# Re-spacing of SBUF buffers across the projection, routing and expert phases: base gap, interleaved weight-split buffers, merged small statistics, one added wait

A Trainium2 kernel in raw Bass, reviewed for correctness before it was run.

## The reference

~~~python
import jax, jax.numpy as jnp
from jax import lax
import numpy as np
D_MODEL = 1024
BATCH = 1
SEQ = 2048
DEPTH = 1
GRID_W = 64
CTX_LEN = 256
D_MIX = D_MODEL
D_CONF = D_MIX // 4
D_SC = D_MIX // 4
GLA_HEADS = 4
GLA_DK = D_MIX // 4 // GLA_HEADS
GLA_DV = D_MIX // 2 // GLA_HEADS
GLA_RANK = 16
GLA_TAU = 16.0
GLA_CHUNK = 32
CONF_K = 31
SC_K = 3
N_EXPERTS = 16
EC_FACTOR = 2
D_EXPERT = D_MODEL
EPS = 1e-6
CONF_IN = 2 * D_CONF
GLA_QK = GLA_HEADS * GLA_DK
GLA_V = GLA_HEADS * GLA_DV
SC_IN = 3 * D_SC
OFF_Q = CONF_IN
OFF_K = OFF_Q + GLA_QK
OFF_V = OFF_K + GLA_QK
OFF_AF = OFF_V + GLA_V
OFF_AB = OFF_AF + GLA_RANK
OFF_R = OFF_AB + GLA_RANK
OFF_SC = OFF_R + GLA_V
D_IN = OFF_SC + SC_IN
SPLITS = [OFF_Q, OFF_K, OFF_V, OFF_AF, OFF_AB, OFF_R, OFF_SC]
kernel_name = 'hybrid_conformer_gla_shortconv_ec_moe_dit'
def rmsnorm(x, w):
    xf = x.astype(jnp.float32)
    y = xf * lax.rsqrt(jnp.mean(xf * xf, axis=-1, keepdims=True) + EPS)
    return (y * w.astype(jnp.float32)).astype(x.dtype)
def layernorm(x, w, b):
    xf = x.astype(jnp.float32)
    mu = jnp.mean(xf, axis=-1, keepdims=True)
    var = jnp.mean(jnp.square(xf - mu), axis=-1, keepdims=True)
    y = (xf - mu) * lax.rsqrt(var + EPS)
    return (y * w.astype(jnp.float32) + b.astype(jnp.float32)).astype(x.dtype)
def modulate(h, shift, scale):
    return h * (1 + scale) + shift
def depthwise_conv(u, w, b):
    K, C = w.shape
    out = lax.conv_general_dilated(u, w[:, None, :].astype(u.dtype), window_strides=(1,),
                                   padding=[(K // 2, K // 2)],
                                   dimension_numbers=('NWC', 'WIO', 'NWC'),
                                   feature_group_count=C)
    return out + b.astype(u.dtype)
def conformer_conv(u, w, b, ln_w, ln_b, grid):
    a, gte = jnp.split(u, 2, axis=-1)
    z = a * jax.nn.sigmoid(gte)
    if grid:
        B, L, C = z.shape
        rows = L // GRID_W
        z = depthwise_conv(z.reshape(B * rows, GRID_W, C), w, b).reshape(B, L, C)
    else:
        z = depthwise_conv(z, w, b)
    return jax.nn.silu(layernorm(z, ln_w, ln_b))
def short_conv(u, w, b):
    bg, cg, xh = jnp.split(u, 3, axis=-1)
    return bg * depthwise_conv(cg * xh, w, b)
def gla_scan(q, k, v, log_a, s0):
    B, H, L, DK = k.shape
    DV = v.shape[-1]
    n = L // GLA_CHUNK
    chunk = lambda t: t.astype(jnp.float32).reshape(B, H, n, GLA_CHUNK, t.shape[-1])
    k_c, v_c, a_c = chunk(k), chunk(v), chunk(log_a)
    b = jnp.cumsum(a_c, axis=3)
    g = b[:, :, :, -1]
    u = jnp.einsum('bhnck,bhncv->bhnkv', k_c * jnp.exp(g[:, :, :, None] - b), v_c)
    def step(s, inp):
        g_n, u_n = inp
        return jnp.exp(g_n)[..., None] * s + u_n, s
    s_fin, s_prev = lax.scan(step, s0.astype(jnp.float32),
                             (jnp.moveaxis(g, 2, 0), jnp.moveaxis(u, 2, 0)))
    if q is None:
        return None, s_fin
    s_prev = jnp.moveaxis(s_prev, 0, 2)
    q_c = chunk(q) * jnp.exp(b)
    k_rel = k_c * jnp.exp(-b)
    scores = jnp.einsum('bhnik,bhnjk->bhnij', q_c, k_rel)
    lower_tri = jnp.tril(jnp.ones((GLA_CHUNK, GLA_CHUNK), dtype=bool))
    scores = jnp.where(lower_tri, scores, 0.0)
    o = (jnp.einsum('bhnij,bhnjv->bhniv', scores, v_c)
         + jnp.einsum('bhnik,bhnkv->bhniv', q_c, s_prev))
    return o.reshape(B, H, L, DV), s_fin
def gla_prepare(q, k, v, af, ab, wa_f, ba_f, wa_b, ba_b):
    B, L, _ = k.shape
    heads = lambda t: t.reshape(B, L, GLA_HEADS, -1).transpose(0, 2, 1, 3)
    decay = lambda z, w, bb: heads(jax.nn.log_sigmoid((z @ w + bb).astype(jnp.float32)) / GLA_TAU)
    qh = None if q is None else heads(q * GLA_DK ** -0.5)
    return qh, heads(k), heads(v), decay(af, wa_f, ba_f), decay(ab, wa_b, ba_b)
def gla_bidirectional(lat, ctx_in):
    flip = lambda t: None if t is None else jnp.flip(t, axis=2)
    ql, kl, vl, alf, alb = lat
    qc, kc, vc, acf, acb = ctx_in
    B, H, _, DK = kl.shape
    zeros = jnp.zeros((B, H, DK, vl.shape[-1]), jnp.float32)
    oc_f, sc_f = gla_scan(qc, kc, vc, acf, zeros)
    oc_b, sc_b = gla_scan(flip(qc), flip(kc), flip(vc), flip(acb), zeros)
    ol_f, _ = gla_scan(ql, kl, vl, alf, sc_f)
    ol_b, _ = gla_scan(flip(ql), flip(kl), flip(vl), flip(alb), sc_b)
    o_lat = ol_f + flip(ol_b)
    o_ctx = None if qc is None else oc_f + flip(oc_b)
    return o_lat, o_ctx
def gla_output(o, r, gn_w):
    B, H, L, DV = o.shape
    o = o.transpose(0, 2, 1, 3)
    o = o * lax.rsqrt(jnp.mean(o * o, axis=-1, keepdims=True) + EPS)
    o = o.reshape(B, L, H * DV) * gn_w.astype(jnp.float32)
    return (o * jax.nn.silu(r.astype(jnp.float32))).astype(r.dtype)
def token_mixer(h, hc, w_in, w_out, conf_dw_w, conf_dw_b, conf_ln_w, conf_ln_b,
                gla_wa_f, gla_ba_f, gla_wa_b, gla_ba_b, gla_gn_w, sc_w, sc_b, ctx_out):
    dec = (gla_wa_f, gla_ba_f, gla_wa_b, gla_ba_b)
    conf_u, q, k, v, af, ab, r, sc_u = jnp.split(h @ w_in, SPLITS, axis=-1)
    if ctx_out:
        c_conf_u, c_q, c_k, c_v, c_af, c_ab, c_r, c_sc_u = jnp.split(hc @ w_in, SPLITS, axis=-1)
    else:
        c_q = None
        c_k, c_v, c_af, c_ab = jnp.split(hc @ w_in[:, OFF_K:OFF_R],
                                         [OFF_V - OFF_K, OFF_AF - OFF_K, OFF_AB - OFF_K], axis=-1)
    o_lat, o_ctx = gla_bidirectional(gla_prepare(q, k, v, af, ab, *dec),
                                     gla_prepare(c_q, c_k, c_v, c_af, c_ab, *dec))
    y = jnp.concatenate([conformer_conv(conf_u, conf_dw_w, conf_dw_b, conf_ln_w, conf_ln_b, True),
                         gla_output(o_lat, r, gla_gn_w),
                         short_conv(sc_u, sc_w, sc_b)], axis=-1) @ w_out
    if not ctx_out:
        return y, None
    yc = jnp.concatenate([conformer_conv(c_conf_u, conf_dw_w, conf_dw_b, conf_ln_w, conf_ln_b, False),
                          gla_output(o_ctx, c_r, gla_gn_w),
                          short_conv(c_sc_u, sc_w, sc_b)], axis=-1) @ w_out
    return y, yc
def expert_choice_ffn(h, router_w, w1, w3, w2):
    B, L, D = h.shape
    cap = EC_FACTOR * L // N_EXPERTS
    aff = jax.nn.softmax(jnp.einsum('bld,de->ble', h, router_w).astype(jnp.float32), axis=-1)
    gate, idx = lax.top_k(jnp.swapaxes(aff, 1, 2), cap)
    bidx = jnp.arange(B)[:, None, None]
    xs = h[bidx, idx]
    hid = jax.nn.silu(jnp.einsum('becd,edf->becf', xs, w1)) * jnp.einsum('becd,edf->becf', xs, w3)
    y = jnp.einsum('becf,efd->becd', hid, w2) * gate[..., None].astype(h.dtype)
    return jnp.zeros_like(h).at[bidx, idx].add(y)
def setup_inputs(seed: int = 0) -> dict:
    key = jax.random.key(seed)
    ks = jax.random.split(key, 32)
    f32 = jnp.float32
    nrm = lambda k, shape, scale: jax.random.normal(k, shape, f32) * scale
    L = DEPTH
    return {
        'x': nrm(ks[0], (BATCH, SEQ, D_MODEL), 1.0),
        'c': nrm(ks[1], (BATCH, D_MODEL), 1.0),
        'ctx': nrm(ks[2], (BATCH, CTX_LEN, D_MODEL), 1.0),
        'c_ctx': nrm(ks[3], (D_MODEL,), 1.0),
        'ada_w': nrm(ks[4], (L, D_MODEL, 6 * D_MODEL), 0.5 * D_MODEL ** -0.5),
        'ada_b': nrm(ks[5], (L, 6 * D_MODEL), 0.02),
        'norm1_w': 1.0 + nrm(ks[6], (L, D_MODEL), 0.02),
        'norm2_w': 1.0 + nrm(ks[7], (L, D_MODEL), 0.02),
        'w_in': nrm(ks[8], (L, D_MODEL, D_IN), D_MODEL ** -0.5),
        'conf_dw_w': nrm(ks[9], (L, CONF_K, D_CONF), CONF_K ** -0.5),
        'conf_dw_b': nrm(ks[10], (L, D_CONF), 0.02),
        'conf_ln_w': 1.0 + nrm(ks[11], (L, D_CONF), 0.02),
        'conf_ln_b': nrm(ks[12], (L, D_CONF), 0.02),
        'gla_wa_f': nrm(ks[13], (L, GLA_RANK, GLA_QK), GLA_RANK ** -0.5),
        'gla_ba_f': nrm(ks[14], (L, GLA_QK), 0.02),
        'gla_wa_b': nrm(ks[15], (L, GLA_RANK, GLA_QK), GLA_RANK ** -0.5),
        'gla_ba_b': nrm(ks[16], (L, GLA_QK), 0.02),
        'gla_gn_w': 1.0 + nrm(ks[17], (L, GLA_V), 0.02),
        'sc_w': nrm(ks[18], (L, SC_K, D_SC), SC_K ** -0.5),
        'sc_b': nrm(ks[19], (L, D_SC), 0.02),
        'w_out': nrm(ks[20], (L, D_MIX, D_MODEL), D_MIX ** -0.5),
        'router_w': nrm(ks[21], (L, D_MODEL, N_EXPERTS), D_MODEL ** -0.5),
        'exp_w1': nrm(ks[22], (L, N_EXPERTS, D_MODEL, D_EXPERT), D_MODEL ** -0.5),
        'exp_w3': nrm(ks[23], (L, N_EXPERTS, D_MODEL, D_EXPERT), D_MODEL ** -0.5),
        'exp_w2': nrm(ks[24], (L, N_EXPERTS, D_EXPERT, D_MODEL), D_EXPERT ** -0.5),
        'final_norm_w': 1.0 + nrm(ks[25], (D_MODEL,), 0.02),
    }
def reference(x, c, ctx, c_ctx, ada_w, ada_b, norm1_w, norm2_w, w_in, conf_dw_w, conf_dw_b,
              conf_ln_w, conf_ln_b, gla_wa_f, gla_ba_f, gla_wa_b, gla_ba_b, gla_gn_w, sc_w, sc_b,
              w_out, router_w, exp_w1, exp_w3, exp_w2, final_norm_w):
    s_lat = jax.nn.silu(c)[:, None, :]
    s_ctx = jax.nn.silu(c_ctx)
    xc = ctx
    for i in range(DEPTH):
        last = i == DEPTH - 1
        m_lat = jnp.split(s_lat @ ada_w[i] + ada_b[i], 6, axis=-1)
        m_ctx = jnp.split(s_ctx @ ada_w[i] + ada_b[i], 6, axis=-1)
        h = modulate(rmsnorm(x, norm1_w[i]), m_lat[0], m_lat[1])
        hc = modulate(rmsnorm(xc, norm1_w[i]), m_ctx[0], m_ctx[1])
        y, yc = token_mixer(h, hc, w_in[i], w_out[i], conf_dw_w[i], conf_dw_b[i], conf_ln_w[i],
                            conf_ln_b[i], gla_wa_f[i], gla_ba_f[i], gla_wa_b[i], gla_ba_b[i],
                            gla_gn_w[i], sc_w[i], sc_b[i], not last)
        x = x + m_lat[2] * y
        h = modulate(rmsnorm(x, norm2_w[i]), m_lat[3], m_lat[4])
        x = x + m_lat[5] * expert_choice_ffn(h, router_w[i], exp_w1[i], exp_w3[i], exp_w2[i])
        if not last:
            xc = xc + m_ctx[2] * yc
            hc = modulate(rmsnorm(xc, norm2_w[i]), m_ctx[3], m_ctx[4])
            xc = xc + m_ctx[5] * expert_choice_ffn(hc, router_w[i], exp_w1[i], exp_w3[i], exp_w2[i])
    return rmsnorm(x, final_norm_w)
_drawn_inputs = setup_inputs
def setup_inputs(seed=0):
    import zlib
    import numpy as np
    out = dict(_drawn_inputs(seed))
    spreads = {}
    factors = {'ctx': 6.679,
     'c_ctx': 8.0,
     'norm1_w': 6.098,
     'norm2_w': 23.129,
     'conf_dw_b': 64.0,
     'conf_ln_w': 200.0,
     'conf_ln_b': 200.0,
     'gla_wa_f': 3.759,
     'gla_ba_f': 64.0,
     'gla_wa_b': 2.969,
     'gla_ba_b': 64.0,
     'gla_gn_w': 64.0,
     'sc_b': 64.0,
     'final_norm_w': 22.204}
    for name, (base, spread) in spreads.items():
        noise = np.random.default_rng([zlib.crc32(name.encode()), seed]).standard_normal(out[name].shape)
        drawn = base * np.exp(spread * noise) if base else spread * noise
        out[name] = __import__('jax').numpy.asarray(drawn.astype(out[name].dtype))
    for name, factor in factors.items():
        out[name] = (out[name] * factor).astype(out[name].dtype)
    return out
~~~

## The kernel before

This version passed the check below.

Parts that the change does not touch are left out, as marked.

~~~python
import math
from contextlib import ExitStack
import concourse.bass as bass
from concourse import mybir
F32 = mybir.dt.float32
F32R = mybir.dt.float32r
BF16 = mybir.dt.bfloat16
F16 = mybir.dt.float16
I32 = mybir.dt.int32
U32 = mybir.dt.uint32
ALU = mybir.AluOpType
ACT = mybir.ActivationFunctionType
AX = mybir.AxisListType
P = 128
D = 1024
KD = D // P
L = 2048
LC = 256
LT = L + LC
NT = L // P
EPS = 1e-6
GRID_W = 64
ROWS = L // GRID_W
CONF_K = 31
DCONF = 256
HEADS = 4
DK = 64
DV = 128
CH = 64
NCH = L // CH
NCC = LC // CH
TAU = 16.0
RANK = 16
OFF_Q, OFF_K, OFF_V, OFF_A, OFF_R, OFF_SC, D_IN = 512, 768, 1024, 1536, 1568, 2080, 2848
NE = 16
CAP = 256
NB = 512
R_C, R_CC, R_N1, R_DWB, R_LNW, R_LNB, R_SCB, R_BA, R_GN, R_SCW, R_DWW, R_AB = (
    0, 8, 16, 24, 26, 28, 30, 32, 36, 40, 46, 108)
NVR = 124
# ... lines 41 to 49 left out
def alloc(nc, stack):
    def sb(name, shape, dt=F32):
        return stack.enter_context(nc.sbuf_tensor(name, shape, dt))
    def ps(name, shape, dt=F32):
        return stack.enter_context(nc.psum_tensor(name, shape, dt))
# ... lines 55 to 69 left out
def phase_project(nc, v, sem, block, low, top, tail):
    V_OF = [OFF_V + P * h for h in range(HEADS)]
# ... lines 72 to 76 left out
    NE_TILES = 3
    AREAS = (4, 0, 1, 2, 3)
# ... lines 79 to 81 left out
    NU, NEARLY = len(units), NE_TILES * len(AREAS)
    LAST = NU - 8
    first = [units.index((i, 0)) for i in range(n_tiles)]
    last_of = [max(u for u in range(NU) if units[u][0] == i) for i in range(n_tiles)]
    tile_at = {col: i for i, (col, _) in enumerate(tiles)}
    NS, NBANK = 3, 3
    split_at = {last_of[i - 2] + 1: i for i in range(NE_TILES, n_tiles)}
# ... lines 89 to 95 left out
    staged = [u for u in range(NU) if kind_of(u) in "bur"]
    slot_of = {u: k % NS for k, u in enumerate(staged)}
    use_of = {u: k // NS for k, u in enumerate(staged)}
    def act_reads(u):
        return sum(kind_of(x) != "a" for x in range(u + 1))
    def dve_reads(u):
        return sum(kind_of(x) == "a" for x in range(u + 1))
    START, PERIOD = 22, 3
    parts = [(h, p) for h in range(HEADS) for p in range(5)]
    NJ = len(parts)
    begins = {START + PERIOD * j: j for j in range(NJ)}
    NSLOT = max(NU + 1, START + PERIOD * NJ + 3)
# ... lines 108 to 120 left out
    LAT_ONLY = ("q1_decay", "k1_decay", "q4_decay", "mid", "kc", "k1", "q1", "q4x", "q4p")
    EXPS = ("abs", "exp", "log", "k3_decay", "fac", "q1_decay", "k1_decay", "q4_decay")
    PRODUCTS = ("a", "sums", "marks", "end", "gsum", "mid", "k3x", "k3p", "kc", "k1", "q1", "q4x", "q4p")
# ... lines 124 to 130 left out
    NK = len(groups) * KD
    NFIRST, NX, NPIECE = 8, 6, 24
    k_steps = {(u, k): [] for u in range(NEARLY) for k in range(KD)}
    turned_by = []
    for a in range(len(AREAS)):
        for m in range(2 * KD if a + 1 < len(AREAS) else 0):
            at = a * NE_TILES * KD + m * 20 // (2 * KD)
            k_steps[at // KD, at % KD].append(KD + 2 * KD * a + m)
    for u in range(NEARLY):
        turned_by.append((turned_by[-1] if u else KD) + sum(len(k_steps[u, k]) for k in range(KD)))
    F, B = slice(0, DK), slice(DK, P)
    taps = [CONF_K // 2] + [t for t in range(CONF_K) if t != CONF_K // 2]
    g_tiles, a_tiles = ([i for i, (_, kind) in enumerate(tiles) if kind == k] for k in "ga")
    conv_start = [first[a_tiles[0]] + 5, first[a_tiles[1]] + 5]
    conv_stop = [first[g_tiles[1]] + 1, LAST - 3]
    NPAIR = L // P + 2
    NSTEP = L // P
    with ExitStack() as st:
        sb, _ = alloc(nc, st)
        zbuf, acc = sb("zbuf", [P, L]), sb("acc", [P, L])
        zone = nc.sbuf_base
        kd, qd, vt = sb("kd", [P, NB]), sb("qd", [P, NB]), sb("vt", [P, NB])
        ke, bs, dm, q1, kc, q4, kp = (sb(n, [P, NB]) for n in ("ke", "bs", "dm", "q1", "kc", "q4", "kp"))
        ktok, vtok, ust = (sb(n, [P, 4, P]) for n in ("ktok", "vtok", "ust"))
        pt, ost = sb("pt", [P, 4, P]), sb("ost", [P, NB])
        wab, af = sb("wab", [P, 2, P]), sb("af", [P, NB])
        begin, m_up = sb("begin", [P, NB], BF16), sb("m_up", [P, P])
        lnq = sb("lnq", [P, 1])
        mg, gsum = sb("mg", [P, 2, NB // CH]), sb("gsum", [P, NB // P])
        fac_k, fac_q = sb("fac_k", [P, NB // P, 2]), sb("fac_q", [P, NB // P, 2])
        one = sb("one", [P, 1])
        wraw = sb("wraw", [P, KD, P])
        gap = sb("gap", [P, 8])
        whi = [sb(f"whi{i}", [P, KD, P], F32R) for i in range(2)]
        wlo = [sb(f"wlo{i}", [P, KD, P], F32R) for i in range(2)]
        stage = [sb(f"stage{i}", [P, NB]) for i in range(NS)]
        v.state = [nc.alloc_sbuf_tensor_at(f"state{g}", [P, NPAIR, DV], F32, offset=top + g * NPAIR * DV * 4)
                   for g in range(HEADS)]
        def at(name, shape, offset, dt=F32):
            return nc.alloc_sbuf_tensor_at(name, shape, dt, offset=offset)
        AREA = KD * NB * 4
        adaw = [at(f"adaw{i}", [P, KD, 256], low + int(off * AREA)) for i, off in enumerate((2, 2.5, 6, 6.5, 3, 3.5))]
        mrow, junk = at("mrow", [P, 2, 256], low + 7 * AREA), at("junk", [P, D], low + 7 * AREA + AREA // 2)
        swide, pick2 = at("swide", [P, KD, 32], low + AREA), at("pick2", [P, 2], low + AREA + KD * P)
        wraw2 = at("wraw2", [P, KD, P], low + AREA + 2 * KD * P)
        xb = [at(f"xb{i}", [P, D], zone + i * D * 4) for i in range(NX)]
        hf = [at(f"hf{i}", [P, 2 * P], zone + NX * D * 4 + i * D) for i in range(4)]
        madd = [at("madd", [P, D], zone + NX * D * 4), xb[5]]
        spare = zone + (NX + 1) * D * 4
        wa_hi, wa_lo = (at(f"wa_{n}", [P, KD, 32], spare + i * D, F32R) for i, n in enumerate(("hi", "lo")))
        m16, a16, m8, a8 = (at(n, [16, P], spare + i * P * 4) for i, n in enumerate(("m16", "a16", "m8", "a8")))
        m8, a8 = m8[0:8, :], a8[0:8, :]
        raw_rows = v.aff[:, :, :].rearrange("p t e -> p (t e)")
        crow, vrow = raw_rows[0:2 * KD, 0:P], raw_rows[:, P:2 * P]
        n8, mcol = raw_rows[0:8, 0:P], raw_rows[:, P:P + 24]
        small = v.pair_decay[:, :, :].rearrange("p h c -> p (h c)")
        st1, st2 = small[:, 0:16], small[:, 16:32]
        modt = small[:, 32:64].rearrange("p (s j) -> p s j", s=2)
        ssq, msq, rst = (sb(n, [P, 18]) for n in ("ssq", "msq", "rst"))
        bank, (zb, bvk, bu, bsf, bsb) = v.bank[0:NBANK], v.bank[NBANK:8]
        tpb = [zb, bvk, bu, bsf]
        S = {n: sem("b_" + n) for n in (
            "w_loaded", "w_hi_ready", "w_lo_ready", "multiplied", "act_read", "gate_ready", "z_ready", "tap_added",
            "conv_stored", "cleared", "filled", "cut", "mask_ready", "wab_loaded0", "wab_loaded1", "a_loaded",
            "k_loaded", "q_loaded", "v_loaded",
            "logits_ready", "head_exps", "head_products", "v_turned",
            "k_turned", "v_read", "k_read", "updated", "u_read", "forward_ready", "u_stored", "q4p_stored", "scores_ready",
            "early_copied", "late_copied", "masked", "outputs_ready", "o_read", "o_stored", "rows_loaded",
            "rows_link", "rows_ready", "rows_stored",
            "c_loaded", "c_turned", "vectors_loaded", "constants_set", "vectors_ready", "silu_exp_ready", "silu_ready",
            "vectors_turned", "ada_multiplied", "ada_read", "mod_turned", "mod_ready", "squares_ready", "roots_ready",
            "wide_ready", "x_log_ready", "x_normal", "x_turned", "h_ready", "h_hi_ready", "h_lo_ready", "dve_link", "piece_added", "pieces_summed",
            "mods_read", "mods_turned")}
        ada_loaded, x_loaded = [sem(f"a_ada{i}") for i in range(6)], [sem(f"a_x{i}") for i in range(NX)]
        stage_stored = [sem(f"b_st{i}") for i in range(NS)]
        state_loaded = [sem(f"b_s{g}") for g in range(HEADS)]
        backward = [sem(f"b_bw{g}") for g in range(HEADS)]
# ... lines 208 to 212 left out
      "k_read": (S["k_read"], NJ), "o_read": (S["o_read"], 4 * HEADS),
# ... lines 214 to 217 left out
        v.stage_done = {r: [(s, 16 * sum(x == i for u, x in slot_of.items() if u < LAST + r))
                            for i, s in enumerate(stage_stored)] for r in range(9)}
        def wait(eng, s, value):
            if value > 0:
# ... lines 222 to 271 left out
        def _(sp):
# ... lines 273 to 278 left out
            def gate_weights(h):
                if h >= 2:
                    sp.wait_ge(S["logits_ready"], 5 * (h - 1))
                for f, (wa, ba) in enumerate(((v.gla_wa_f, v.gla_ba_f), (v.gla_wa_b, v.gla_ba_b))):
                    d = slice(f * DK, (f + 1) * DK)
                    sp.dma_start(wab[f * RANK:(f + 1) * RANK, h % 2, d], wa[0, :, h * DK:(h + 1) * DK]
# ... lines 285 to 404 left out
        def _(pool):
            def store(u):
                i, n = units[u]
                _, tok, w = area(n)
                col = tiles[i][0]
                pool.wait_ge(S["act_read"], act_reads(u))
                pool.dma_start(v.uT[col:col + width(i), tok:tok + w], stage[slot_of[u]][0:width(i), 0:w]
                               ).then_inc(stage_stored[slot_of[u]], 16)
            def query_store(j):
# ... lines 414 to 446 left out
        def _(act):
# ... lines 448 to 534 left out
            def square(i):
                act.wait_ge(x_loaded[i % NX], 16 * (i // NX + 1))
                wait(act, "squares_ready", i)
                nc.scalar.activation(junk[:, :], xb[i % NX][:, :], ACT.Square,
                                     accum_out=ssq[:, i:i + 1]).then_inc(S["squares_ready"], 1)
            def root(g):
                c = slice(2 * g, 2 * g + 2)
                act.wait_ge(S["squares_ready"], 2 * g + 2)
                nc.scalar.activation(msq[:, c], ssq[:, c], ACT.Ln, bias=v.epsc[:, :], scale=1.0 / D
                                     ).then_inc(S["x_log_ready"], 1)
                act.wait_ge(S["x_log_ready"], g + 1)
                nc.scalar.activation(rst[:, c], msq[:, c], ACT.Exp, scale=-0.5).then_inc(S["roots_ready"], 1)
            def normal(i):
                act.wait_ge(S["roots_ready"], i // 2 + 1)
                nc.scalar.activation(xb[i % NX][:, :], xb[i % NX][:, :], ACT.Copy, scale=rst[:, i:i + 1]
                                     ).then_inc(S["x_normal"], 1)
            def prepare(g):
# ... lines 552 to 828 left out
        def _(pe):
# ... lines 830 to 845 left out
            def turn_rows(n):
# ... lines 847 to 849 left out
                wait(pe, "h_ready", n - 3)
                for t, i in enumerate(groups[g]):
                    last = nc.tensor.transpose(tpb[n % 4][:, t * P:(t + 1) * P], xb[i % NX][:, k * P:(k + 1) * P],
                                               v.ident[:, :])
# ... lines 854 to 895 left out
            def scores(j):
# ... lines 897 to 902 left out
                for t in range(4):
                    o = slice(t * P, (t + 1) * P)
                    for early, (half, bk) in enumerate(((F, bsf), (B, bsb))):
                        for e in (0, 1):
                            nc.tensor.matmul(halves(bk[:, o])[:, :, e, :], (kc if e == early else dm)[half, o],
# ... lines 908 to 971 left out
def tail_stage(nc, v, sem, low, high):
    NBK, TILES = L // NB, NB // P
    HALF = D // 2
    NQ = 2 * NT
# ... lines 976 to 984 left out
    if True:
        AREA = KD * NB * 4
        def area(n, part):
            return place(low + (4 * part + n) * AREA)[0]
        cat = [area(0, i)(f"cat{i}", [P, KD, NB]) for i in range(2)]
        take = area(0, 1)
        sr_first, scu_first = [take(f"srf{i}", [P, NB]) for i in range(2)], take("scuf", [P, 3, NB + 2])
        wo_hi, wo_lo = ([area(1 + i, part)(f"{n}{i}", [P, 4, D], F32R) for i in range(2)]
                        for part, n in enumerate(("wo_hi", "wo_lo")))
        raw = [area(1 + i, 1)(f"wo_raw{i}", [P, 4, D]) for i in range(2)]
        take = area(3, 0)
# ... lines 996 to 1009 left out
        pieces = take("pieces", [P, P])
        ssq, lns, rst = (take("o_" + n, [P, NT]) for n in ("ssq", "lns", "rst"))
        nmax, esum, erec = (take("o_" + n, [P, NT]) for n in ("nmax", "esum", "erec"))
        assert at[0] <= nc.sbuf_usable_end
# ... lines 1014 to 1018 left out
        S = {n: sem("d_" + n) for n in (
# ... lines 1020 to 1355 left out
        def scalar_body(act):
# ... lines 1357 to 1365 left out
            def row_root(t):
                c = slice(t, t + 1)
                act.wait_ge(S["x2_ready"], 2 * t + 2)
                nc.scalar.activation(h2[t % 2][:, :], xt[t % 2][:, :], ACT.Square, accum_out=ssq[:, c]
                                     ).then_inc(S["row_squares"], 1)
                act.wait_ge(S["row_squares"], t + 1)
                nc.scalar.activation(lns[:, c], ssq[:, c], ACT.Ln, bias=v.epsc[:, :], scale=1.0 / D
                                     ).then_inc(S["row_log"], 1)
                act.wait_ge(S["row_log"], t + 1)
                nc.scalar.activation(rst[:, c], lns[:, c], ACT.Exp, scale=-0.5).then_inc(S["row_root"], 1)
            def turned(t, b):
                act.wait_ge(S["turned"], 2 * t + b + 1)
# ... lines 1378 to 1502 left out
        def vector_body(dve):
# ... lines 1504 to 1522 left out
            def normal(t):
                dve.wait_ge(S["row_root"], t + 1)
                nc.vector.scalar_tensor_tensor(h2[t % 2][:, :], xt[t % 2][:, :], rst[:, t:t + 1], mb[:, 2, :],
                                               ALU.mult, ALU.mult).then_inc(S["h2_link"], 1)
                dve.wait_ge(S["h2_link"], t + 1)
# ... lines 1528 to 1571 left out
def route_stage(nc, v, sem, low, high):
    SUB = 16
    GE = 8
    FAR = 4096
    HALF_WAY = 24576.0
    ROUNDS, EXACT = 15, 11
    GATES = 2
    TD = 7
# ... lines 1580 to 1586 left out
    if True:
        AREA = KD * NB * 4
# ... lines 1589 to 1606 left out
        assert at[0] <= v.short_at + 3 * (NB + 2) * 4
        take, at = place(low + 6 * AREA + 4096 * 1)
        hot_high, hot_low, hot_token = (take(n, [P, 2 * NT, SUB, GE], F16, 2) for n in ("hot_high", "hot_low", "hot_token"))
        slot_above, slot = take("slot_above", [P, NE, NT]), take("slot", [P, NE, NT])
        high16, low16 = take("high16", [P, NT, NE], F16, 2), take("low16", [P, NT, NE], F16, 2)
        found = take("found", [P, 2, SUB, GE], F16, 2)
        assert at[0] <= high
        bgate = [v.bank[5], v.bank[7]]
        bcnt, babove, bthr, beq, btok, bfound = (v.bank[i] for i in (0, 1, 2, 3, 4, 6))
        S = {n: sem("r_" + n) for n in (
            "apart_ready", "row_ready", "quarter_ready", "steps_made", "mask8_ready", "scan_set", "steps_set", "lanes_ready",
            "before_ready", "far_ready", "same_ready",
            "aff_turned", "aff_stored", "silu_ready", "bias_loaded", "parts_counted", "counts_summed", "thr_spread", "thr_turned",
            "masks_ready", "scans_ready", "above_ranked", "ties_ranked", "above_read", "hot_low_ready", "low_weighted",
            "tokens_placed", "hot_high_ready", "blocks_ready", "found_ready", "list_ready", "gate_ready",
            "pick_far", "pick_ready", "dve_link")}
        ada_loaded = [sem(f"r_ada{i}") for i in range(4)]
        v.aff_stored = S["aff_stored"]
        v.hot_free = (S["blocks_ready"], 1)
        def by_half(ap):
            return ap.rearrange("p t (g e) -> p (t g) e", e=GE)
        def ranked(bank):
            return bank[:, 0:NT * NE].rearrange("p (e t) -> p e t", t=NT)
        def gate_loads(sp):
            for i in range(4):
                o = 5 * D + i * 256
                sp.dma_start(adaw[i][:, :, :], v.ada_w[0, :, o:o + 256].rearrange("(k p) n -> p k n", p=P)
                             ).then_inc(ada_loaded[i], 16)
            sp.dma_start(bias2[:, :], v.ada_b[0, 5 * D:].partition_broadcast(P)).then_inc(S["bias_loaded"], 16)
        def first_expert(sp):
            for key in RAW_ORDER:
                load_expert(sp, v, 0, key)
        def weights_out(sp):
            sp.dma_start(v.aff_rows.rearrange("(t p) e -> p t e", p=P), v.aff[:, :, :]).then_inc(S["aff_stored"], 16)
        def masks(pool):
            pool.iota(apart[:, :], pattern=[[1, P]], base=P, channel_multiplier=-1).then_inc(S["apart_ready"], 1)
            pool.iota(row[:, :], pattern=[[0, 1]], base=0, channel_multiplier=1).then_inc(S["row_ready"], 1)
            pool.iota(quarter[:, :], pattern=[[1, 4]], base=0, channel_multiplier=0).then_inc(S["quarter_ready"], 1)
# ... lines 1645 to 1693 left out
        def emit(block):
            @block.tensor
            def _(pe):
# ... lines 1697 to 1745 left out
                for s in range(2):
                    r = slice(s * 64, s * 64 + 64)
                    for b in range(SUB):
                        last = nc.tensor.matmul((btok, bcnt)[s][:, 0:NE].rearrange("p (g e) -> p g e", e=GE),
                                                pick[r, b, :], found[r, :, b, :],
                                                start=(b == 0), stop=(b == SUB - 1))
                last.then_inc(S["list_ready"], 1)
            @block.scalar
            def _(act):
# ... lines 1755 to 1770 left out
            def _(dve):
# ... lines 1772 to 1805 left out
                def flat(ap):
                    return ap.rearrange("p e t -> p (e t)")
                for i, (src, cum) in enumerate(((above, cum_above), (eq, cum_eq))):
                    dve.wait_ge(S["masks_ready"], i + 1)
                    nc.vector.tensor_tensor_scan(flat(cum[:, :, :]), flat(begin[:, :, :]), flat(src[:, :, :]), 0.0,
# ... lines 1811 to 1842 left out
                gate_rows(0)
                dve.wait_ge(S["list_ready"], 1)
                for s, bank in enumerate((btok, bcnt)):
                    nc.vector.tensor_scalar(v.gidx[s][:, :], bank[:, 0:1], 0.0, None, ALU.add
                                            ).then_inc(v.s_gather_index, 1)
                for s, bank in enumerate((btok, bcnt)):
                    nc.vector.tensor_copy(v.tok[:, :, s], bank[:, 0:NE])
                link(gate_rows(1))
        route = Env()
# ... lines 1852 to 1856 left out
RAW_ORDER = [(0, 0), (1, 0), (0, 1), (1, 1), (2, 0), (2, 1)]
def load_expert(sp, v, e, key):
    m, a = key
    one = bass.ds(e, 1)
    if m < 2:
        w = (v.exp_w1, v.exp_w3)[m]
        src = w[0, one, :, a * 512:(a + 1) * 512].rearrange("o (k p) n -> p (o k) n", p=P)
    else:
        src = v.exp_w2[0, one, a * 512:(a + 1) * 512, :].rearrange("o (k p) n -> p (o k) n", p=P)
    sp.dma_start(v.raw[key][:, :, :], src).then_inc(v.s_raw[key], 16)
def phase_experts(nc, v, sem, block, start):
    NI, NR = 24, 4
    FD = KD
    with ExitStack() as st:
        _, ps = alloc(nc, st)
        at = [start]
        def sb(name, shape, dt=F32):
            tile = nc.alloc_sbuf_tensor_at(name, shape, dt, offset=at[0])
            at[0] += -(-math.prod(shape[1:]) * 4 // 32) * 32
            return tile
        raw, raw_loaded = v.raw, v.s_raw
        shi = [sb(f"shi{i}", [P, D], F32R) for i in range(NR)]
        slo = [sb(f"slo{i}", [P, D], F32R) for i in range(NR)]
        xs_words = [sb(f"xs{i}", [P, D], F32R) for i in range(2)]
        xs = [t[:, :].bitcast(F32) for t in xs_words]
        at[0] += 32
        xt_hi, xt_lo = sb("xt_hi", [P, KD, CAP], F32R), sb("xt_lo", [P, KD, CAP], F32R)
        at[0] += 224
        ht_hi, ht_lo = sb("ht_hi", [P, FD, CAP], F32R), sb("ht_lo", [P, FD, CAP], F32R)
        sil = [sb(f"sil{i}", [P, CAP]) for i in range(2)]
        hft = [sb(f"hft{i}", [P, CAP]) for i in range(2)]
        yo = [sb(f"yo{i}", [P, D]) for i in range(2)]
        pause = sb("epause", [P, 2])
        ident_r = nc.alloc_sbuf_tensor_at("ident_r", [P, P], F32R, offset=v.vcol_at)
        gates = [sb(f"gates{i}", [P, NE]) for i in range(2)]
        fw, junk = sb("fw", [P, D]), sb("fjunk", [P, D])
        ssq, msq, rst, nt = (sb("f_" + n, [P, NT + 2]) for n in ("ssq", "msq", "rst", "nt"))
        spare = [sb(f"spare{i}", [P, D]) for i in range(3)]
        gidx = v.gidx
        sidx = [sb(f"sidx{i}", [P, 1], U32) for i in range(2)]
        bh = [ps(f"bh{i}", [P, 512]) for i in range(2)]
        bt = [ps(f"ebt{i}", [P, 512]) for i in range(2)]
        by = [ps(f"eby{i}", [P, 512]) for i in range(4)]
        S = {n: sem("e_" + n) for n in (
            "w_hi_ready", "w_lo_ready", "item_multiplied", "silu_ready", "hidden_ready", "hidden_hi_ready",
            "hidden_lo_ready", "turned", "x_hi_ready", "x_lo_ready", "y_ready", "gathered0", "gathered1",
            "scattered0", "scattered1", "scatter_over", "gates_loaded0", "gates_loaded1", "scatter_index_ready",
            "pause_set", "carried", "weight_loaded", "squares_ready", "row_ready", "rows_stored", "sum_ready",
            "row_log_ready", "row_root_ready", "last_summed", "picked_ready", "picked_stored", "ident_ready", "dve_link")}
        S["gather_index_ready"] = v.s_gather_index
        rows_loaded = [sem(f"e_rows{g}") for g in range(5)]
        ROW_GROUPS = ((0, 3), (3, 7), (7, 11), (11, 15), (15, 16))
        last_item = {(0, 0): 6, (1, 0): 7, (0, 1): 14, (1, 1): 15, (2, 0): 19, (2, 1): 23}
        def wait(eng, s, value):
            if not isinstance(value, int) or value > 0:
# ... lines 1912 to 1917 left out
        def item_dst(buf, n):
            ap = buf[n % NR][:, :]
            return ap.rearrange("p (k c) -> p k c", k=KD) if n < 16 else ap
        def group(t):
            return next(g for g, (first, end) in enumerate(ROW_GROUPS) if first <= t < end)
        def rows(t):
            g = group(t)
# ... lines 1925 to 1933 left out
        if True:
            @block.sync
            def _(sp):
# ... lines 1937 to 1941 left out
                sp.wait_ge(S["scatter_over"], NE - 1)
                for g, (first, end) in enumerate(ROW_GROUPS):
                    if g:
                        sp.wait_ge(S["w_lo_ready"], (NE - 1) * NI + last_item[RAW_ORDER[g - 1]] + 1)
# ... lines 1946 to 2007 left out
            def _(pe):
# ... lines 2009 to 2019 left out
                def down(f, s, half):
                    c, w, n = slice(s * P, (s + 1) * P), slice(half * 512, (half + 1) * 512), 16 + f
                    return mm3(nc, by[2 * s + half][:, :], ht_hi[:, f, c], ht_lo[:, f, c],
                               shi[n % NR][:, w], slo[n % NR][:, w], start=(f == 0), stop=(f == FD - 1))
                def body(e, first, last_e):
                    pe.wait_ge(S["x_lo_ready"], e * 4 + 4)
                    for f in range(FD):
                        wait(pe, S["hidden_ready"], e * FD + (f - 1))
                        for m in range(2):
                            n = 2 * f + m
                            pe.wait_ge(S["w_lo_ready"], e * NI + (n + 1))
                            for k in range(KD):
                                c = slice(k * P, (k + 1) * P)
                                last = mm3(nc, bh[f % 2][:, m * CAP:(m + 1) * CAP], shi[n % NR][:, c], slo[n % NR][:, c],
                                           xt_hi[:, k, :], xt_lo[:, k, :], start=(k == 0), stop=(k == KD - 1))
                            last.then_inc(S["item_multiplied"], 1)
                    if not last_e:
                        turn(e + 1, 0)
                        turn(e + 1, 1)
                    for f in range(FD - NR if last_e else FD):
                        if f == 2 and not last_e:
                            turn(e + 1, 2)
# ... lines 2042 to 2051 left out
                    if last_e:
                        for s in range(2):
                            for f in range(FD - NR, FD):
                                if s == 0:
                                    pe.wait_ge(S["w_lo_ready"], e * NI + 16 + f + 1)
# ... lines 2057 to 2068 left out
            def _(act):
                def split(e, n):
                    key = item_slot(n)
                    if n in (0, 1, 8, 9, 16, 20):
                        act.wait_ge(raw_loaded[key], e * 16 + 16)
                    wait(act, S["item_multiplied"], e * NI + (n - NR + 1))
                    nc.scalar.activation(item_dst(shi, n), item_src(n), ACT.Copy).then_inc(S["w_hi_ready"], 1)
                def silu(e, f):
                    act.wait_ge(S["item_multiplied"], e * NI + (2 * f + 2))
# ... lines 2078 to 2087 left out
                def squares(first, end):
                    for t in range(first, end):
                        first_t, end_t = ROW_GROUPS[group(t)]
                        act.wait_ge(rows_loaded[group(t)], 16 * (end_t - first_t))
                        wait(act, S["squares_ready"], t)
                        nc.scalar.activation(junk[:, :], rows(t), ACT.Square, accum_out=ssq[:, t:t + 1]
                                             ).then_inc(S["squares_ready"], 1)
                def root(first, end):
                    c = slice(first, end)
                    act.wait_ge(S["squares_ready"], end)
                    nc.scalar.activation(msq[:, c], ssq[:, c], ACT.Ln, bias=v.epsc[:, :], scale=1.0 / D
                                         ).then_inc(S["row_log_ready"], 1)
                    n_logs[0] += 1
                    act.wait_ge(S["row_log_ready"], n_logs[0])
                    nc.scalar.activation(rst[:, c], msq[:, c], ACT.Exp, scale=-0.5).then_inc(S["row_root_ready"], 1)
                n_logs = [0]
                def body(e, first, last):
                    for f in range(FD + 1):
                        if not (first and f < NR // 2):
                            split(e, 2 * f)
                            if last and f >= 5:
# ... lines 2109 to 2122 left out
                        split(e, 21)
                        squares(11, 12)
                        split(e, 22)
                        squares(12, 13)
                        split(e, 23)
                        squares(13, 16)
                        root(10, 16)
                    else:
                        for j in range(0, 4, 2):
                            tok_hi(e + 1, j)
                            tok_hi(e + 1, j + 1)
                            split(e, 18 + j)
                            split(e, 19 + j)
                        split(e, 22)
                        split(e, 23)
                act.wait_ge(*v.hot_free)
                nc.scalar.activation(ident_r[:, :], v.ident[:, :], ACT.Copy).then_inc(S["ident_ready"], 1)
                for n in range(NR):
                    split(0, n)
                for j in range(4):
                    tok_hi(0, j)
                loop(act, body)
                for s in range(2):
                    act.wait_ge(S["sum_ready"], s + 1)
                    act.wait_ge(S["squares_ready"], NT + s)
                    nc.scalar.activation(junk[:, :], yo[s][:, :], ACT.Square, accum_out=ssq[:, NT + s:NT + s + 1]
                                         ).then_inc(S["squares_ready"], 1)
                    root(NT + s, NT + s + 1)
            @block.vector
            def _(dve):
                link = linker(dve, S["dve_link"])
                def split(e, n):
                    dve.wait_ge(S["w_hi_ready"], e * NI + (n + 1))
                    nc.vector.tensor_tensor(item_dst(slo, n), item_src(n), item_dst(shi, n), ALU.subtract
                                            ).then_inc(S["w_lo_ready"], 1)
                def hid(e, f):
                    dve.wait_ge(S["silu_ready"], e * FD + (f + 1))
# ... lines 2160 to 2171 left out
                def index(dst, e, s, signal):
                    nc.vector.tensor_scalar(dst[s][:, :], v.tok[:, :, s][:, bass.ds(e, 1)], 0.0, None, ALU.add
                                            ).then_inc(signal, 1)
                def roots(first, end):
                    c = slice(first, end)
                    dve.wait_ge(S["squares_ready"], end)
                    link(nc.vector.tensor_scalar(msq[:, c], ssq[:, c], 1.0 / D, EPS, ALU.mult, ALU.add))
                    rsqrt(nc, link, rst[:, c], msq[:, c], nt[:, c])
                def normal(first, end):
                    if first == 0:
                        dve.wait_ge(S["weight_loaded"], 16)
                    for t in range(first, end):
                        if t >= 4:
                            dve.wait_ge(S["row_root_ready"], 1 if t < 10 else 2)
                        nc.vector.scalar_tensor_tensor(rows(t), rows(t), rst[:, t:t + 1], fw[:, :],
                                                       ALU.mult, ALU.mult).then_inc(S["row_ready"], 1)
                def picked(s):
# ... lines 2189 to 2199 left out
                def finished(s):
                    dve.wait_ge(S["row_root_ready"], 3 + s)
                    nc.vector.scalar_tensor_tensor(yo[s][:, :], yo[s][:, :], rst[:, NT + s:NT + s + 1], fw[:, :],
                                                   ALU.mult, ALU.mult).then_inc(S["picked_ready"], 1)
                def result(e, s):
# ... lines 2205 to 2212 left out
                def body(e, first, last):
# ... lines 2214 to 2216 left out
                    for f in range(FD + 1):
                        if not (first and f < NR // 2):
                            split(e, 2 * f)
                            split(e, 2 * f + 1)
# ... lines 2221 to 2254 left out
                    else:
# ... lines 2256 to 2261 left out
                        split(e, 23)
                for n in range(NR):
                    split(0, n)
                for j in range(4):
                    tok_lo(0, j)
                loop(dve, body)
def trunk_kernel(nc, v):
    in_use = []
    v.prep, v.intra, v.upd, v.modrows = (nc.dram_tensor(n, shape, F32, kind="Internal").ap() for n, shape in (
        ("prep", (HEADS, P, L)), ("intra", (HEADS, P, L)), ("upd", (HEADS, P, L // P + 2, DV)), ("modrows", (3 * D,))))
    v.aff_rows = v.accT[0:NE, :].rearrange("a (b e) -> (a b) e", e=NE)
    def sem(name):
        in_use.append(nc.alloc_semaphore(name=name))
        return in_use[-1]
    with ExitStack() as keep:
        sb, ps = alloc(nc, keep)
        v.ident = sb("ident", [P, P])
        v.epsc = sb("epsc", [P, 1])
        v.vcol_at = -(-nc.sbuf_base // 32) * 32
        v.vcol = sb("vcol", [P, P])
        v.scol = sb("scol", [P, KD, 2])
        v.shift1, v.scale1 = sb("shift1", [P, 2, KD]), sb("scale1", [P, 2, KD])
        v.pair_decay = sb("pair_decay", [P, HEADS, L // P + 2])
        v.aff = sb("aff", [P, NT, NE])
        v.tok = sb("tok", [P, NE, 2])
        low = nc.sbuf_base
        with nc.Block() as block:
            with ExitStack() as hst:
                hsb, ps = alloc(nc, hst)
                v.h_hi, v.h_lo = hsb("h_hi", [P, L // NB, KD, NB], F32R), hsb("h_lo", [P, L // NB, KD, NB], F32R)
                high = nc.sbuf_base
                v.bank = [ps(f"bank{i}", [P, 512]) for i in range(8)]
                with ExitStack() as cst:
                    csb, _ = alloc(nc, cst)
                    v.hc_hi, v.hc_lo = csb("hc_hi", [P, KD, LC], F32R), csb("hc_lo", [P, KD, LC], F32R)
                tail = tail_stage(nc, v, sem, low, high)
                n_tail = len(in_use)
                phase_project(nc, v, sem, block, low, high, tail)
                project = in_use[n_tail:]
                def recycle():
                    nc.clear_and_free_semaphores(project)
                    v.s_raw = {k: sem(f"e_raw{k[0]}{k[1]}") for k in RAW_ORDER}
                    v.s_gather_index = sem("e_gather_index_ready")
                    v.route = route_stage(nc, v, sem, low, high)
                v.recycle = recycle
                v.gate2 = nc.alloc_sbuf_tensor_at("gate2", [P, D], F32, offset=low)
                v.raw = {(m, a): nc.alloc_sbuf_tensor_at(f"raw{m}{a}", [P, KD, 512] if m < 2 else [P, 4, D], F32,
                                                         offset=low + D * 4 + i * KD * 512 * 4)
                         for i, (m, a) in enumerate(RAW_ORDER)}
                v.gidx = [nc.alloc_sbuf_tensor_at(f"gidx{s}", [P, 1], U32, offset=nc.sbuf_usable_end // 32 * 32 - 64 + 32 * s)
                          for s in range(2)]
                tail.emit(block)
                v.route.emit(block)
            phase_experts(nc, v, sem, block, low + D * 4 + len(RAW_ORDER) * KD * 512 * 4)
_INS = ['x', 'c', 'ctx', 'c_ctx', 'ada_w', 'ada_b', 'norm1_w', 'norm2_w', 'w_in', 'conf_dw_w', 'conf_dw_b',
        'conf_ln_w', 'conf_ln_b', 'gla_wa_f', 'gla_ba_f', 'gla_wa_b', 'gla_ba_b', 'gla_gn_w', 'sc_w', 'sc_b',
        'w_out', 'router_w', 'exp_w1', 'exp_w3', 'exp_w2', 'final_norm_w']
_OUTS = [((1, 2048, 1024), 'float32')]
_SCRATCH = {'mods': (2, 5 * D), 'uT': (D_IN, LT), 'accT': (2 * P, L), 'oT': (HEADS * DV, L), 'h2d': (L, D), 'x2d': (L, D)}
def kernel(**inputs):
# ... lines 2322 to 2327 left out
    for name in _INS:
        a = _np.ascontiguousarray(inputs[name])
        arrays[f"in_{name}_dram"] = a
        v.__dict__[name] = nc.dram_tensor(f"in_{name}_dram", a.shape, _mybir.dt.from_np(a.dtype),
                                          kind="ExternalInput").ap()
    for name, shape in _SCRATCH.items():
        v.__dict__[name] = nc.dram_tensor(name, shape, _mybir.dt.float32, kind="Internal").ap()
    for i, (shape, dtype) in enumerate(_OUTS):
        dt = _mybir.dt.from_np(_np.dtype(dtype))
        v.__dict__[f"out{i}"] = nc.dram_tensor(f"out_{i}_dram", shape, dt, kind="ExternalOutput").ap()
# ... lines 2338 to 2342 left out
~~~

## The change

The change gives the matmul operands chosen offsets modulo 256 bytes. A 192-byte gap goes in front of `h_hi`, `gap` is widened in front of `whi`, and a `behind(shift)` helper places the split expert weights (now interleaved as high and low pairs), `xt` and `ht`. Space is recovered by keeping the projection's `msq` in the still unused `v.tok` and by packing four expert statistics into one tile. Because `shi3` now lies on the router's `found` tile, ScalarE waits for `list_ready` before it writes that buffer.

~~~diff
--- before.py
+++ after.py
@@ -159,9 +159,9 @@
         mg, gsum = sb("mg", [P, 2, NB // CH]), sb("gsum", [P, NB // P])
         fac_k, fac_q = sb("fac_k", [P, NB // P, 2]), sb("fac_q", [P, NB // P, 2])
         one = sb("one", [P, 1])
         wraw = sb("wraw", [P, KD, P])
-        gap = sb("gap", [P, 8])
+        gap = sb("gap", [P, 24])
         whi = [sb(f"whi{i}", [P, KD, P], F32R) for i in range(2)]
         wlo = [sb(f"wlo{i}", [P, KD, P], F32R) for i in range(2)]
         stage = [sb(f"stage{i}", [P, NB]) for i in range(NS)]
         v.state = [nc.alloc_sbuf_tensor_at(f"state{g}", [P, NPAIR, DV], F32, offset=top + g * NPAIR * DV * 4)
@@ -185,9 +185,10 @@
         n8, mcol = raw_rows[0:8, 0:P], raw_rows[:, P:P + 24]
         small = v.pair_decay[:, :, :].rearrange("p h c -> p (h c)")
         st1, st2 = small[:, 0:16], small[:, 16:32]
         modt = small[:, 32:64].rearrange("p (s j) -> p s j", s=2)
-        ssq, msq, rst = (sb(n, [P, 18]) for n in ("ssq", "msq", "rst"))
+        ssq, rst = (sb(n, [P, 18]) for n in ("ssq", "rst"))
+        msq = v.tok[:, :, :].rearrange("p e s -> p (e s)")[:, 0:18]
         bank, (zb, bvk, bu, bsf, bsb) = v.bank[0:NBANK], v.bank[NBANK:8]
         tpb = [zb, bvk, bu, bsf]
         S = {n: sem("b_" + n) for n in (
             "w_loaded", "w_hi_ready", "w_lo_ready", "multiplied", "act_read", "gate_ready", "z_ready", "tap_added",
@@ -1622,8 +1623,9 @@
             "pick_far", "pick_ready", "dve_link")}
         ada_loaded = [sem(f"r_ada{i}") for i in range(4)]
         v.aff_stored = S["aff_stored"]
         v.hot_free = (S["blocks_ready"], 1)
+        v.found_free = (S["list_ready"], 1)
         def by_half(ap):
             return ap.rearrange("p t (g e) -> p (t g) e", e=GE)
         def ranked(bank):
             return bank[:, 0:NT * NE].rearrange("p (e t) -> p e t", t=NT)
@@ -1874,24 +1876,30 @@
             tile = nc.alloc_sbuf_tensor_at(name, shape, dt, offset=at[0])
             at[0] += -(-math.prod(shape[1:]) * 4 // 32) * 32
             return tile
         raw, raw_loaded = v.raw, v.s_raw
-        shi = [sb(f"shi{i}", [P, D], F32R) for i in range(NR)]
-        slo = [sb(f"slo{i}", [P, D], F32R) for i in range(NR)]
+        def behind(shift):
+            at[0] += (shift - at[0]) % 256
+        shi, slo = [], []
+        for i, shift in enumerate((0, 32, 64, 96)):
+            behind(shift)
+            shi.append(sb(f"shi{i}", [P, D], F32R))
+            slo.append(sb(f"slo{i}", [P, D], F32R))
         xs_words = [sb(f"xs{i}", [P, D], F32R) for i in range(2)]
         xs = [t[:, :].bitcast(F32) for t in xs_words]
-        at[0] += 32
+        behind(192)
         xt_hi, xt_lo = sb("xt_hi", [P, KD, CAP], F32R), sb("xt_lo", [P, KD, CAP], F32R)
-        at[0] += 224
+        behind(96)
         ht_hi, ht_lo = sb("ht_hi", [P, FD, CAP], F32R), sb("ht_lo", [P, FD, CAP], F32R)
         sil = [sb(f"sil{i}", [P, CAP]) for i in range(2)]
         hft = [sb(f"hft{i}", [P, CAP]) for i in range(2)]
         yo = [sb(f"yo{i}", [P, D]) for i in range(2)]
         pause = sb("epause", [P, 2])
         ident_r = nc.alloc_sbuf_tensor_at("ident_r", [P, P], F32R, offset=v.vcol_at)
         gates = [sb(f"gates{i}", [P, NE]) for i in range(2)]
         fw, junk = sb("fw", [P, D]), sb("fjunk", [P, D])
-        ssq, msq, rst, nt = (sb("f_" + n, [P, NT + 2]) for n in ("ssq", "msq", "rst", "nt"))
+        small = sb("f_small", [P, 4 * (NT + 2)])
+        ssq, msq, rst, nt = (small[:, i * (NT + 2):(i + 1) * (NT + 2)] for i in range(4))
         spare = [sb(f"spare{i}", [P, D]) for i in range(3)]
         gidx = v.gidx
         sidx = [sb(f"sidx{i}", [P, 1], U32) for i in range(2)]
         bh = [ps(f"bh{i}", [P, 512]) for i in range(2)]
@@ -2137,8 +2145,10 @@
                         split(e, 23)
                 act.wait_ge(*v.hot_free)
                 nc.scalar.activation(ident_r[:, :], v.ident[:, :], ACT.Copy).then_inc(S["ident_ready"], 1)
                 for n in range(NR):
+                    if n == NR - 1:
+                        act.wait_ge(*v.found_free)
                     split(0, n)
                 for j in range(4):
                     tok_hi(0, j)
                 loop(act, body)
@@ -2287,8 +2297,10 @@
         low = nc.sbuf_base
         with nc.Block() as block:
             with ExitStack() as hst:
                 hsb, ps = alloc(nc, hst)
+                hsb("h_gap", [P, 48])
+                low = nc.sbuf_base
                 v.h_hi, v.h_lo = hsb("h_hi", [P, L // NB, KD, NB], F32R), hsb("h_lo", [P, L // NB, KD, NB], F32R)
                 high = nc.sbuf_base
                 v.bank = [ps(f"bank{i}", [P, 512]) for i in range(8)]
                 with ExitStack() as cst:
~~~

## The check

The check is the build for the chip, then a run in the instruction-level simulator with its race detector on. The run must end, and the outputs must be finite and agree with the reference within bounds. The ways it can end:

A. it passes
B. a data race: two accesses to the same memory (SBUF, PSUM or DRAM) that nothing orders, a PSUM bank conflict among them
C. a semaphore race: a wait that different increments can meet, or an increment or clear that is not ordered with a wait and can change what the wait sees
D. deadlock or hang: instructions wait on each other for ever, whether the build finds the cycle, the simulator stops, or the run times out
E. NaN or inf turns up in an output or on the way
F. wrong values: finite, but they differ from the reference by more than the check allows
G. a read of memory that was never written or still holds another tile's data, or an access out of bounds
H. the build refuses the kernel: no space, an operand or instruction that the hardware rules do not allow, or a check of the builder such as low-precision accumulation
I. the chip stops the program with an error

## The review, before the run

**Space, projection.** Relative to `high`, the visible buffers used to end near 78,880 bytes. `gap` adds 64 and dropping `msq` removes a 96-byte slot, so they now end near 78,848. The base also moves up by 192. The persistent tiles before `low` take 2,688 bytes. If the allocator starts at 192, then `low` becomes 3,072, a multiple of 256, and the projection ends at about 212,992. That is the 208 KiB limit the Trainium skill's SBUF page gives. The fit is tight, and the 96 bytes saved are what makes it fit.

**Space, experts.** `start` is `low + 102400`, so `behind(0)` adds nothing under that base. The later paddings are 32, 32, 32, 96 and 160, against 32 and 224 before. The merged `small` saves 96, so the total stays at 107,360 bytes. The end is 212,832, below `gidx` at 212,928. The tail's `assert at[0] <= nc.sbuf_usable_end` moves by 192 with `low`, and its slack is not shown.

**Router tiles under the expert buffers.** From `start`, the router has `hot_high` at 0, `hot_low` at 8192, `hot_token` at 16384, `slot_above` at 24576, then `slot`, `high16`, `low16`, and `found` at 27648 to 28160.
- `shi0` (0–4096), `shi1` (8224–12320) and `shi2` (16448–20544) lie only on hot tiles. `act.wait_ge(*v.hot_free)` already had to cover every block matmul, since the old `shi0` and `shi1` covered all of `hot_high`. `hot_token` feeds the same stage.
- `shi3` (24672–28768) covers `found` and the slot tiles. ScalarE now waits for `list_ready`, which the last list matmul increments. Reads of the slot tiles precede the hot tiles, then the blocks, `found` and the list, so they are ordered transitively.
- All `slo` buffers are written by VectorE, which has itself passed `dve.wait_ge(S["list_ready"], 1)` and `gate_rows(1)` in program order.

**Deadlock and semaphores.** `list_ready` has one increment, and both waits ask for 1. The list matmuls come before any expert work on TensorE, and VectorE reaches its splits only after the list. Nothing leading to the list needs `split(0, 3)`. `recycle` clears only the projection's semaphores. `v.found_free` is set beside `v.hot_free`, so it exists when the experts are emitted.

**Least trusted place.** `shi3` ends 96 bytes past `high`. Those bytes used to belong to `slo3`, written by VectorE after `gate_rows(1)`. ScalarE now writes them after `list_ready` alone. `assert at[0] <= high` suggests that the router's other region begins at `high`.
- If that region opens with `adaw`, constants or `pick`, their readers finish before the list, because the list is TensorE's last router work.
- Only `bias2`, presumably read by `gate_rows`, would race there. The load order, `adaw` first and then `bias2`, suggests it lies at least 32 KiB further on.
- `xs` and `xt_hi` also move, by 96 and 160 bytes, over that region. The old gathers and ScalarE writes had to avoid `bias2` there too.

**`msq` in `v.tok`.** The view is 32 columns, of which 18 are used. ScalarE writes and reads it behind `x_log_ready`. VectorE writes `v.tok` only after the whole route. No other early use is visible.

**`gidx` over the projection's `rst`.** This may be a new overlap at the top of SBUF. The `rst` reads happen before the activations are even projected, so the order is safe.

**Merged `small`.** The four column ranges 0–18, 18–36, 36–54 and 54–72 are disjoint. The callers shown only slice columns, which works on an access pattern.

**Base move.** `low` is reassigned before the tail, the projection, `gate2`, `raw` and the experts use it, so they all move together. The 64-byte move of `whi`, `wlo` and `stage` against the tail's fixed offsets matters only at a tail-buffer border, and the tail's placements are hidden.

**Numerics.** No arithmetic changes.

Chances: A 68, B 14, C 1, D 2, E 1, F 2, G 3, H 8, I 1.

Forecast: A

## The result

The version passed the check. It also gave the right result on a Trainium2 chip.

## An earlier try

An earlier version of this change failed with a data race:

~~~text
RaceCondition: Single-core race (core 0)
WRITE(shi3_11249) without proper synchronization with prior op WRITE(found_8113) which is DVE instruction #1156, but this WRITE is only synchronized with DVE instructions through #1155.
Prior Instruction I-11232 : DVE TensorTensor wait:S[r_blocks_ready]>=1 out=[dt.float16@found_8113_set:[[256, 128], [1, 256]]] in=[dt.float32@bank6_set:[[512, 128], [1, 256]], dt.float32@same8_8080_set:[[128, 128], [0, 2], [1, 128]]] op=AluOpType.mult  update:S[r_found_ready]++1
Current Instruction I-13299 : ACT Activation out=[dt.float32r@shi3_11249_set:[[1024, 128], [1, 1024]]] in=[dt.float32@raw10_8032_set+128:[[4096, 128], [512, 8], [1, 128]], 0, 1, 0] func=ActivationFunctionType.Copy  update:S[e_w_hi_ready]++1
~~~

From that version to this one:

~~~diff
--- before.py
+++ after.py
@@ -1618,18 +1618,19 @@
             "apart_ready", "row_ready", "quarter_ready", "steps_made", "mask8_ready", "scan_set", "steps_set", "lanes_ready",
             "before_ready", "far_ready", "same_ready",
             "aff_turned", "aff_stored", "silu_ready", "bias_loaded", "parts_counted", "counts_summed", "thr_spread", "thr_turned",
             "masks_ready", "scans_ready", "above_ranked", "ties_ranked", "above_read", "hot_low_ready", "low_weighted",
             "tokens_placed", "hot_high_ready", "blocks_ready", "found_ready", "list_ready", "gate_ready",
             "pick_far", "pick_ready", "dve_link")}
         ada_loaded = [sem(f"r_ada{i}") for i in range(4)]
         v.aff_stored = S["aff_stored"]
         v.hot_free = (S["blocks_ready"], 1)
+        v.found_free = (S["list_ready"], 1)
         def by_half(ap):
             return ap.rearrange("p t (g e) -> p (t g) e", e=GE)
         def ranked(bank):
             return bank[:, 0:NT * NE].rearrange("p (e t) -> p e t", t=NT)
         def gate_loads(sp):
             for i in range(4):
                 o = 5 * D + i * 256
                 sp.dma_start(adaw[i][:, :, :], v.ada_w[0, :, o:o + 256].rearrange("(k p) n -> p k n", p=P)
                              ).then_inc(ada_loaded[i], 16)
@@ -1879,30 +1880,31 @@
         def behind(shift):
             at[0] += (shift - at[0]) % 256
         shi, slo = [], []
         for i, shift in enumerate((0, 32, 64, 96)):
             behind(shift)
             shi.append(sb(f"shi{i}", [P, D], F32R))
             slo.append(sb(f"slo{i}", [P, D], F32R))
         xs_words = [sb(f"xs{i}", [P, D], F32R) for i in range(2)]
         xs = [t[:, :].bitcast(F32) for t in xs_words]
-        behind(224)
+        behind(192)
         xt_hi, xt_lo = sb("xt_hi", [P, KD, CAP], F32R), sb("xt_lo", [P, KD, CAP], F32R)
-        behind(128)
+        behind(96)
         ht_hi, ht_lo = sb("ht_hi", [P, FD, CAP], F32R), sb("ht_lo", [P, FD, CAP], F32R)
         sil = [sb(f"sil{i}", [P, CAP]) for i in range(2)]
         hft = [sb(f"hft{i}", [P, CAP]) for i in range(2)]
         yo = [sb(f"yo{i}", [P, D]) for i in range(2)]
         pause = sb("epause", [P, 2])
         ident_r = nc.alloc_sbuf_tensor_at("ident_r", [P, P], F32R, offset=v.vcol_at)
         gates = [sb(f"gates{i}", [P, NE]) for i in range(2)]
         fw, junk = sb("fw", [P, D]), sb("fjunk", [P, D])
-        ssq, msq, rst, nt = (sb("f_" + n, [P, NT + 2]) for n in ("ssq", "msq", "rst", "nt"))
+        small = sb("f_small", [P, 4 * (NT + 2)])
+        ssq, msq, rst, nt = (small[:, i * (NT + 2):(i + 1) * (NT + 2)] for i in range(4))
         spare = [sb(f"spare{i}", [P, D]) for i in range(3)]
         gidx = v.gidx
         sidx = [sb(f"sidx{i}", [P, 1], U32) for i in range(2)]
         bh = [ps(f"bh{i}", [P, 512]) for i in range(2)]
         bt = [ps(f"ebt{i}", [P, 512]) for i in range(2)]
         by = [ps(f"eby{i}", [P, 512]) for i in range(4)]
         S = {n: sem("e_" + n) for n in (
             "w_hi_ready", "w_lo_ready", "item_multiplied", "silu_ready", "hidden_ready", "hidden_hi_ready",
             "hidden_lo_ready", "turned", "x_hi_ready", "x_lo_ready", "y_ready", "gathered0", "gathered1",
@@ -2138,18 +2140,20 @@
                             tok_hi(e + 1, j)
                             tok_hi(e + 1, j + 1)
                             split(e, 18 + j)
                             split(e, 19 + j)
                         split(e, 22)
                         split(e, 23)
                 act.wait_ge(*v.hot_free)
                 nc.scalar.activation(ident_r[:, :], v.ident[:, :], ACT.Copy).then_inc(S["ident_ready"], 1)
                 for n in range(NR):
+                    if n == NR - 1:
+                        act.wait_ge(*v.found_free)
                     split(0, n)
                 for j in range(4):
                     tok_hi(0, j)
                 loop(act, body)
                 for s in range(2):
                     act.wait_ge(S["sum_ready"], s + 1)
                     act.wait_ge(S["squares_ready"], NT + s)
                     nc.scalar.activation(junk[:, :], yo[s][:, :], ACT.Square, accum_out=ssq[:, NT + s:NT + s + 1]
                                          ).then_inc(S["squares_ready"], 1)
~~~

## Which parts matter

Each of these was run through the same check:

- the change without its part at lines 163 to 163 (from `gap = sb("gap", [P, 8])`) of the kernel before: passed the check
- the change without its part at lines 189 to 189 (from `ssq, msq, rst = (sb(n, [P, 18]) for n in ("ssq", "msq", "rst"))`) of the kernel before: was refused by the build ("AssertionError: ran out of SBUF while allocating tensor rst (dt.float32[128, 18]); need 72B, have 56B (base=229288, top=229344) /   line 2310, in trunk_kernel: phase_project(nc, v, sem, block, low, high, tail) /   line 189, in phase_project: ssq, msq, rst = (sb(n, [P, 18]) for n in ("ssq", "msq", "rst"))")
- the change without its part at lines 2141 to 2291 (from `split(0, n)`) of the kernel before: failed with a data race ("RaceCondition: Single-core race (core 0) / WRITE(shi3_11249) without proper synchronization with prior op WRITE(found_8113) which is DVE instruction #1156, but this WRITE is only synchronized with DVE instructions through #1155. / Prior Instruction I-11232 : DVE TensorTensor wait:S[r_blocks_ready]>=1 out=[dt.float16@found_8113_set:[[256, 128], [1, 256]]] in=[dt.float32@bank6_set:[[512, 128], [1, 256]], dt.float32@same8_8080_set:[[128, 128], [0, 2], [1, 128]]] op=AluOpType.mult  update:S[r_found_ready]++1")

## Why

Two places carried the most risk, and a run decides each.

**`shi3` over the router's `found`.** From the expert start, the router's `place(low + 6 * AREA + 4096 * 1)` puts `found` at bytes 27648 to 28160. The interleaved layout puts `shi3` over that range: about 24736 to 28832 by a count of the visible lines, or 24672 to 28768 if `behind(0)` adds nothing. Before the change, the four `shi` tiles ended at byte 16384, inside the hot tiles, so `act.wait_ge(*v.hot_free)` was enough.

It is not enough for `found`. The VectorE multiply that writes `found` itself waits for `r_blocks_ready>=1`, the same event that releases ScalarE. Nothing then orders the write of `shi3` after the write of `found`. The earlier try, without the new wait, stopped there: WRITE(`shi3`) was ordered only through DVE #1155, and the `found` write is #1156.

The run without lines 2141 to 2291 gave the same report. That part also contains the `h_gap` lines. The earlier try kept them and failed the same way, so the missing wait is the common cause.

The added `act.wait_ge(*v.found_free)` waits for `list_ready`. The last list matmul increments it with `last.then_inc(S["list_ready"], 1)`, and those matmuls read `found`. The wait thus covers both the write and the reads. It stands only before `n == NR - 1`, because the other three `shi` tiles stay on the hot tiles.

**`slo` tiles.** VectorE writes them after its own `dve.wait_ge(S["list_ready"], 1)` in program order. No report named them.

**Space in the projection.** With `msq` still a tile, the build stopped at `rst`: "need 72B, have 56B (base=229288, top=229344)". In the passing version `rst` takes the place `msq` had and ends at 229288, which leaves 56 bytes. Any further small tile of that size would break it.

**`msq` in `v.tok`.** `root` writes and reads it on ScalarE with `act.wait_ge(S["x_log_ready"], g + 1)` between. The visible writes of `v.tok` come after `list_ready`. An early write to `v.tok` could have broken the norms. The run reported no race there and its values agreed.

**Space in the experts.** Counted back from the printed `base=229288` with 32-byte rounding, the visible allocations give `low` = 19392, which is 192 modulo 256. `behind(0)` then adds 64, and `sidx1` ends its slot at 229216. If `sbuf_usable_end` equals the printed top, `gidx` starts at 229280. Four separate statistics would add 96 bytes and lay `sidx1` on `gidx0`. That is a count, not run. The merged `small` uses the disjoint column ranges 0–18, 18–36, 36–54 and 54–72.

**The widened `gap`.** Its removal also passed, so the result does not depend on it.

**What stays open.** `shi3` runs past `high`, by 160 bytes on the same count, where router tiles whose definitions are not shown may lie. The detector's silence says that any accesses there are ordered, but not by which line. The result also does not say what the offsets modulo 256 gain.

## On a chip

The simulator pass leaves open whether the chosen offsets modulo 256 change matmul or copy speed, and the chip run reported here speaks only of a right result. Nothing shown, neither a skill page nor the code, states such a rule for matmul operands or engine copies.

## The review in hindsight

The deciding step was right: "`shi3` (24672–28768) covers `found` and the slot tiles. ScalarE now waits for `list_ready`". The earlier try and the run without the wait both failed on exactly this pair. The tool message adds what the printed code leaves out: the `found` write waits for the same `blocks_ready` as ScalarE.

It was also right that the 96-byte slot of `msq` decides the fit. The build refused the version that kept it.

The absolute addresses were guesses. "If the allocator starts at 192" and the limit of 212,992 do not match the printed `top=229344`. By the visible allocations, `low` is 192 modulo 256, so "`behind(0)` adds nothing", stated under the guessed base, does not hold. On this count it adds 64, and every later expert tile placed by `sb` sits 64 bytes further on. The overlap conclusion survived because `shi3` covers `found` either way.

The place it trusted least, the bytes past `high`, gave no report in any run.

## What to carry to other kernels

When tiles are moved inside memory that an earlier phase also uses, recompute which old tiles each new one covers, and check the wait of the engine that writes it. A wait that covered the old neighbour may be the very event that starts the next write of the new one, as `blocks_ready` was for `found`. Where space is tight, count each small tile at its rounded slot size, because one 72-byte tile decided whether this kernel built.
